# Start of the first FFN: reworked RMS-norm statistics (broadcast sum, ScalarE reciprocal square root with one Newton step, PE warm-up matmuls) and reordered modulation dot products

A Trainium2 kernel in Tile, reviewed for correctness before it was run.

## The reference

~~~python
import jax, jax.numpy as jnp
from jax import lax
import numpy as np
D_MODEL = 1024
BATCH = 1
SEQ = 512
DEPTH = 2
CHUNK = 64
LEFT_CHUNKS = 8
BAND = (LEFT_CHUNKS + 1) * CHUNK
HEAD_DIM = 64
N_HEADS_A = 8
N_HEADS_C = 8
WIDTH_A = N_HEADS_A * HEAD_DIM
WIDTH_C = N_HEADS_C * HEAD_DIM
POOL_WINDOWS = (2, 4, 8, 16)
N_POOL_GROUPS = 4
POOL_GROUP_DIM = 128
WIDTH_B = N_POOL_GROUPS * POOL_GROUP_DIM
REL_CLIP = 128
N_REL = 2 * REL_CLIP + 1
N_BRANCHES = 3
D_FF = 2816
Q_BLOCK = 128
N_MOD = 9
EPS = 1e-6
NEG_INF = -1e30
SPLIT_SIZES = (WIDTH_A, WIDTH_A, WIDTH_A, WIDTH_B, WIDTH_C, WIDTH_C, WIDTH_C, N_HEADS_C, N_BRANCHES * D_MODEL)
D_IN = sum(SPLIT_SIZES)
SPLIT_POINTS = tuple(int(p) for p in np.cumsum(SPLIT_SIZES)[:-1])
kernel_name = "hybrid_chunk_causal_encoder"
def rms_norm(x, gain):
    xf = x.astype(jnp.float32)
    y = xf * lax.rsqrt(jnp.mean(xf * xf, axis=-1, keepdims=True) + EPS)
    return (y * gain.astype(jnp.float32)).astype(x.dtype)
def modulate(h, shift, scale):
    return h * (1 + scale[:, None, :]) + shift[:, None, :]
def swiglu(h, w_gate, w_up, w_down):
    return (jax.nn.silu(h @ w_gate) * (h @ w_up)) @ w_down
def chunked_relpos_attention(q, k, v, gq, gk, rel_bias):
    B, S, H, dh = q.shape
    nc = S // CHUNK
    qf = rms_norm(q, gq).astype(jnp.float32) * (dh ** -0.5)
    kf = rms_norm(k, gk).astype(jnp.float32)
    qc = qf.reshape(B, nc, CHUNK, H, dh)
    pad = ((0, 0), (LEFT_CHUNKS * CHUNK, 0), (0, 0), (0, 0))
    kp = jnp.pad(kf, pad).reshape(B, nc + LEFT_CHUNKS, CHUNK, H, dh)
    vp = jnp.pad(v, pad).reshape(B, nc + LEFT_CHUNKS, CHUNK, H, dh)
    band_idx = np.arange(nc)[:, None] + np.arange(LEFT_CHUNKS + 1)[None, :]
    kb = kp[:, band_idx].reshape(B, nc, BAND, H, dh)
    vb = vp[:, band_idx].reshape(B, nc, BAND, H, dh)
    logits = jnp.einsum('bnqhd,bnkhd->bhnqk', qc, kb)
    rel = np.arange(CHUNK)[:, None] + LEFT_CHUNKS * CHUNK - np.arange(BAND)[None, :]
    rel_idx = np.clip(rel, -REL_CLIP, REL_CLIP) + REL_CLIP
    bias = rel_bias[:, rel_idx].astype(jnp.float32)
    valid = np.repeat(band_idx >= LEFT_CHUNKS, CHUNK, axis=1)
    logits = jnp.where(valid[None, None, :, None, :], logits + bias[None, :, None], NEG_INF)
    p = jax.nn.softmax(logits, axis=-1).astype(v.dtype)
    out = jnp.einsum('bhnqk,bnkhd->bnqhd', p, vb)
    return out.reshape(B, S, H * dh)
def multiscale_pool(u, w_pool, pool_scale):
    B, S, _ = u.shape
    uf = u.astype(jnp.float32)
    cs = jnp.concatenate([jnp.zeros((B, 1, WIDTH_B), jnp.float32), jnp.cumsum(uf, axis=1)], axis=1)
    t = jnp.arange(S, dtype=jnp.float32)
    diffs = []
    for g, w in enumerate(POOL_WINDOWS):
        sl = slice(g * POOL_GROUP_DIM, (g + 1) * POOL_GROUP_DIM)
        csg = cs[:, :, sl]
        upper = csg[:, 1:]
        lower = jnp.pad(csg[:, :S + 1 - w], ((0, 0), (w - 1, 0), (0, 0)))
        count = jnp.minimum(t + 1, float(w))[None, :, None]
        diffs.append((upper - lower) / count - uf[:, :, sl])
    d = jnp.stack(diffs, axis=2).astype(u.dtype)
    y = jnp.einsum('bsgc,gce->bsge', d, w_pool).reshape(B, S, WIDTH_B)
    return y * pool_scale
def forgetting_attention(q, k, v, gq, gk, f_logit):
    B, S, H, dh = q.shape
    qf = rms_norm(q, gq).astype(jnp.float32) * (dh ** -0.5)
    kf = rms_norm(k, gk).astype(jnp.float32)
    cum_logf = jnp.cumsum(jax.nn.log_sigmoid(f_logit.astype(jnp.float32)), axis=1)
    cum_k = cum_logf.transpose(0, 2, 1)
    kpos = jnp.arange(S)
    def block(i):
        start = i * Q_BLOCK
        qb = lax.dynamic_slice_in_dim(qf, start, Q_BLOCK, axis=1)
        cq = lax.dynamic_slice_in_dim(cum_k, start, Q_BLOCK, axis=2)
        logits = jnp.einsum('bqhd,bkhd->bhqk', qb, kf) + (cq[..., None] - cum_k[:, :, None, :])
        qpos = start + jnp.arange(Q_BLOCK)
        mask = kpos[None, :] <= qpos[:, None]
        logits = jnp.where(mask[None, None], logits, NEG_INF)
        p = jax.nn.softmax(logits, axis=-1).astype(v.dtype)
        return jnp.einsum('bhqk,bkhd->bqhd', p, v)
    out = lax.map(block, jnp.arange(S // Q_BLOCK))
    return out.transpose(1, 0, 2, 3, 4).reshape(B, S, H * dh)
def hybrid_mixer(h, w_in, qk_gain, rel_bias, forget_bias, w_pool, pool_scale, w_branch, w_out):
    B, S, _ = h.shape
    proj = h @ w_in
    qa, ka, va, ub, qc, kc, vc, f_lin, g_lin = jnp.split(proj, SPLIT_POINTS, axis=-1)
    ha = lambda t: t.reshape(B, S, N_HEADS_A, HEAD_DIM)
    hc = lambda t: t.reshape(B, S, N_HEADS_C, HEAD_DIM)
    ya = chunked_relpos_attention(ha(qa), ha(ka), ha(va), qk_gain[0], qk_gain[1], rel_bias)
    yb = multiscale_pool(ub, w_pool, pool_scale)
    yc = forgetting_attention(hc(qc), hc(kc), hc(vc), qk_gain[2], qk_gain[3], f_lin + forget_bias)
    ys = jnp.stack([ya, yb, yc], axis=2)
    branch = jnp.einsum('bsnw,nwd->bsnd', ys, w_branch)
    gates = jax.nn.sigmoid(g_lin.reshape(B, S, N_BRANCHES, D_MODEL))
    merged = jnp.sum(gates * branch, axis=2)
    return merged @ w_out
def setup_inputs(seed: int = 0) -> dict:
    key = jax.random.key(seed)
    ks = jax.random.split(key, 18)
    nrm = lambda k, shape, s: jax.random.normal(k, shape, jnp.float32) * s
    return {
        "x": nrm(ks[0], (BATCH, SEQ, D_MODEL), 1.0),
        "c": nrm(ks[1], (BATCH, D_MODEL), 1.0),
        "w_ada": nrm(ks[2], (DEPTH, D_MODEL, N_MOD * D_MODEL), 0.5 * D_MODEL ** -0.5),
        "b_ada": nrm(ks[3], (DEPTH, N_MOD * D_MODEL), 0.02),
        "norm_gain": 1.0 + nrm(ks[4], (DEPTH, 3, D_MODEL), 0.05),
        "ffn_w_gate": nrm(ks[5], (DEPTH, 2, D_MODEL, D_FF), D_MODEL ** -0.5),
        "ffn_w_up": nrm(ks[6], (DEPTH, 2, D_MODEL, D_FF), D_MODEL ** -0.5),
        "ffn_w_down": nrm(ks[7], (DEPTH, 2, D_FF, D_MODEL), D_FF ** -0.5),
        "w_in": nrm(ks[8], (DEPTH, D_MODEL, D_IN), D_MODEL ** -0.5),
        "qk_gain": 1.0 + nrm(ks[9], (DEPTH, 4, HEAD_DIM), 0.05),
        "rel_bias": nrm(ks[10], (DEPTH, N_HEADS_A, N_REL), 0.5),
        "forget_bias": 1.0 + 3.0 * jax.random.uniform(ks[11], (DEPTH, N_HEADS_C), jnp.float32),
        "w_pool": nrm(ks[12], (DEPTH, N_POOL_GROUPS, POOL_GROUP_DIM, POOL_GROUP_DIM), POOL_GROUP_DIM ** -0.5),
        "pool_scale": 1.0 + nrm(ks[13], (DEPTH, WIDTH_B), 0.05),
        "w_branch": nrm(ks[14], (DEPTH, N_BRANCHES, WIDTH_A, D_MODEL), WIDTH_A ** -0.5),
        "w_out": nrm(ks[15], (DEPTH, D_MODEL, D_MODEL), D_MODEL ** -0.5),
    }
def reference(x, c, w_ada, b_ada, norm_gain, ffn_w_gate, ffn_w_up, ffn_w_down, w_in, qk_gain,
              rel_bias, forget_bias, w_pool, pool_scale, w_branch, w_out):
    B = x.shape[0]
    c_act = jax.nn.silu(c)
    for l in range(DEPTH):
        mod = (c_act @ w_ada[l] + b_ada[l]).reshape(B, N_MOD, D_MODEL)
        h = modulate(rms_norm(x, norm_gain[l, 0]), mod[:, 0], mod[:, 1])
        x = x + 0.5 * mod[:, 2][:, None, :] * swiglu(h, ffn_w_gate[l, 0], ffn_w_up[l, 0], ffn_w_down[l, 0])
        h = modulate(rms_norm(x, norm_gain[l, 1]), mod[:, 3], mod[:, 4])
        x = x + mod[:, 5][:, None, :] * hybrid_mixer(h, w_in[l], qk_gain[l], rel_bias[l], forget_bias[l],
                                                      w_pool[l], pool_scale[l], w_branch[l], w_out[l])
        h = modulate(rms_norm(x, norm_gain[l, 2]), mod[:, 6], mod[:, 7])
        x = x + 0.5 * mod[:, 8][:, None, :] * swiglu(h, ffn_w_gate[l, 1], ffn_w_up[l, 1], ffn_w_down[l, 1])
    return x
_drawn_inputs = setup_inputs
def setup_inputs(seed=0):
    import zlib
    import numpy as np
    out = dict(_drawn_inputs(seed))
    spreads = {}
    factors = {'norm_gain': 2.765, 'qk_gain': 8.0, 'rel_bias': 4.331, 'pool_scale': 5.154}
    for name, (base, spread) in spreads.items():
        noise = np.random.default_rng([zlib.crc32(name.encode()), seed]).standard_normal(out[name].shape)
        drawn = base * np.exp(spread * noise) if base else spread * noise
        out[name] = __import__('jax').numpy.asarray(drawn.astype(out[name].dtype))
    for name, factor in factors.items():
        out[name] = (out[name] * factor).astype(out[name].dtype)
    return out
~~~

## The kernel before

This version passed the check below.

Parts that the change does not touch are left out, as marked.

~~~python
import contextlib
import numpy as np
import concourse.bass as bass
import concourse.tile as tile
from concourse import mybir
from concourse.masks import make_identity
F32 = mybir.dt.float32
F32R = mybir.dt.float32r
I32 = mybir.dt.int32
AF = mybir.ActivationFunctionType
ALU = mybir.AluOpType
AX = mybir.AxisListType
P = 128
T = 512
D = 1024
KD = D // P
FF = 2816
KF = FF // P
L = 2
H = 8
HD = 64
NT = T // P
EPS = 1e-6
NEG = -1e30
BIG = 3.0e38
WINDOWS = (2, 4, 8, 16)
FVOFF = (0, 128, 384, 768)
FVLEN = 1280
def encoder_kernel(tc, xT, c, w_ada, b_ada, gains, w_gate, w_up, w_down, w_qkv, w_f, w_ubg,
# ... lines 30 to 32 left out
    def open_pool(**kw):
        p = tc.tile_pool(**kw)
        pools.append(p)
        return p.__enter__()
    cp = open_pool(name="consts", bufs=1)
    sb = open_pool(name="sb", bufs=1)
    ps = open_pool(name="ps", bufs=4, space=bass.MemoryType.PSUM)
    dr = open_pool(name="dr", bufs=1, space=bass.MemoryType.DRAM)
    mm = nc.tensor.matmul
    uid = [0]
    NB, NRAW = 17, 2
# ... lines 44 to 46 left out
    def st(shape, dt, tag, bufs):
        return sb.tile(shape, dt, tag=tag, bufs=bufs, name=nm(tag))
    def acc(shape=(P, T)):
        return ps.tile(list(shape), F32, tag="acc", bufs=4, name=nm("acc"))
    def mmt(shape=(P, T)):
        return ps.tile(list(shape), F32, tag="mm", bufs=4, name=nm("mm"))
    def blk(tag, dt=F32R):
        bufs = {"xv": 4, "v2": 4, "b": NB}[tag]
        return st([P, 2, T], dt, tag, bufs)
    def t1(cols=T):
        return st([P, cols], F32, "t1", 2)
    def t2(cols=T):
        return st([P, cols], F32, "t2", 3)
    pe = [0.0]
    tasks = []
    polling = [False]
    class Task:
        def __init__(self, due, fn, group=None):
            self.due, self.fn, self.group = due, fn, group
        def run(self):
            fn, self.fn = self.fn, None
            if fn is not None:
                fn()
    def later(delay, fn, group=None):
        t = Task(pe[0] + delay, fn, group)
        tasks.append(t)
        return t
    def poll(everything=False, group=None):
        if polling[0]:
            return
        polling[0] = True
        while True:
            ready = [t for t in tasks if t.fn is None or everything or t.due <= pe[0]
                     or (group is not None and t.group == group)]
            if not ready:
                break
            t = min(ready, key=lambda z: z.due)
            tasks.remove(t)
            t.run()
        polling[0] = False
    def triple(o, lh, ll, rh, rl, start, stop):
        poll()
        mm(o, lh, rh, start=start, stop=False)
        mm(o, lh, rl, start=False, stop=False)
        mm(o, ll, rh, start=False, stop=stop)
        pe[0] += 3.0 * max(o.shape[-1], 256) / T
    def add_product(o, lefts, rights, start):
        for k, ((lh, ll), (rh, rl)) in enumerate(zip(lefts, rights)):
            poll()
            mm(o, lh, rh, start=start and k == 0, stop=False, skip_group_check=True)
            mm(o, lh, rl, start=False, stop=False, skip_group_check=True)
            mm(o, ll, rh, start=False, stop=k == 3, skip_group_check=True)
            pe[0] += 3.0 * HALF / T
    ident = cp.tile([P, P], F32, name="ident")
    make_identity(nc, ident)
    ones = cp.tile([P, P], F32, name="ones")
    nc.vector.memset(ones, 1.0)
    silc = [st([P, D], F32, "b", NB)]
    sil_dram = dr.tile([1, D], F32, name="sil_dram")
    crow = st([1, D], F32, "b", NB)
    nc.scalar.dma_start(crow, c)
    nc.scalar.activation(crow, crow, AF.Silu)
    x_blocks, squares, crows = [], [], []
    for b in range(4):
        xb = blk("xv", F32)
        nc.sync.dma_start(xb, xT[:, 2 * b:2 * b + 2, :])
        x_blocks.append(xb)
        sq = st([P, 2, T], F32, "wlo" if b else "whi", 3)
        for a in range(2):
            nc.scalar.activation(sq[:, a, :], xb[:, a, :], AF.Square)
        squares.append(sq)
        if b < 2:
            pc = mmt()
            mm(pc, ones[0:1, :], crow[:, b * T:(b + 1) * T], start=True, stop=True)
            crows.append(pc)
    for b, pc in enumerate(crows):
        nc.scalar.copy(silc[0][:, b * T:(b + 1) * T], pc)
    badac = cp.tile([P, L, 9, KD], F32, name="badac")
    nc.sync.dma_start(badac, b_ada)
    gainc = cp.tile([P, L, 3, KD], F32, name="gainc")
    nc.sync.dma_start(gainc, gains)
    qkgc = cp.tile([P, L, 4], F32, name="qkgc")
    psc = cp.tile([P, L, 4], F32, name="psc")
    fbc = cp.tile([H, L], F32, name="fbc")
    icnt = cp.tile([P, 4, 16], F32, name="icnt")
    qg8 = cp.tile([P, L, 4], F32, name="qg8")
    def late_inputs():
        for tile_, src in ((qkgc, qk_gain), (psc, pool_scale), (fbc, fbias), (icnt, inv_cnt)):
            nc.sync.dma_start(tile_, src)
        nc.sync.dma_start(sil_dram, crow)
        nc.vector.tensor_scalar(qg8, qkgc, HD ** -0.5, None, op0=ALU.mult)
    hhi = cp.tile([P, KD, T], F32R, name="hhi")
    hlo = cp.tile([P, KD, T], F32R, name="hlo")
    x_dram = dr.tile([4, P, 2 * T], F32, name="x_dram")
    fv_dram = [dr.tile([H, FVLEN], F32, name=f"fv_dram{l}") for l in range(L)]
    last = {}
    @contextlib.contextmanager
    def after(what):
        if what in last:
            with tc.issue_after(last[what]):
                yield
        else:
            yield
    modc = cp.tile([P, L, 9, KD], F32, name="modc")
    apre = cp.tile([P, L, 3, KD], F32, name="apre")
    def mod_step(l, j, d, tag="raw"):
        raw = st([P, D], F32, tag, {"v2": 4, "raw": NRAW, "b": NB}[tag])
        with after("dma"):
            nc.sync.dma_start(raw, w_ada[l, j, d])
        dot = lambda: mod_dot(raw, l, j, d)
        return dot() if in_start[0] else dot
    def mod_dot(raw, l, j, d):
        m = modc[:, l, j, d:d + 1]
        with after("norm"):
            dot = nc.vector.tensor_tensor_reduce(out=raw, in0=raw, in1=silc[0], scale=1.0,
                                                 scalar=badac[:, l, j, d:d + 1], op0=ALU.mult, op1=ALU.add,
                                                 accum_out=m).ins
        s, kind = divmod(j, 3)
        if kind == 1:
            g = gainc[:, l, s, d:d + 1]
            if in_start[0]:
                nc.scalar.activation(apre[:, l, s, d:d + 1], m, AF.Identity, scale=g, bias=g)
                return dot
            return nc.vector.scalar_tensor_tensor(apre[:, l, s, d:d + 1], m, 1.0, g, op0=ALU.add, op1=ALU.mult).ins
        if kind == 2:
            nc.vector.tensor_scalar(m, m, 0.5, None, op0=ALU.mult)
    mod_queue = [(l, j, d) for l in range(L) for j in range(9) for d in range(KD)][16:]
    mod_ptr = [0]
    in_start = [True]
    mod_credit = [0.0]
    mod_tag = ["v2"]
    loaded = []
    def mod_pop(behind=1):
        mod_flush(behind)
        if mod_ptr[0] < len(mod_queue):
            loaded.append(mod_step(*mod_queue[mod_ptr[0]], mod_tag[0]))
            mod_ptr[0] += 1
    def mod_due(l, j):
        return min(len(mod_queue), (l * 9 + j + 1) * 8 - 16)
    def mod_flush(behind=0):
        while len(loaded) > behind:
            loaded.pop(0)()
    def mod_need(l, j):
        while mod_ptr[0] < mod_due(l, j):
            mod_pop(2)
        while mod_ptr[0] - len(loaded) < mod_due(l, j):
            loaded.pop(0)()
    MOD_RATE = [1.0]
    in_ffn = [True]
    gate = {}
    quiet = [0]
    @contextlib.contextmanager
    def behind(engine):
        if engine in gate:
            with tc.issue_after(gate[engine]):
                yield
        else:
            yield
    def side_work(side=True):
        mod_flush()
        if quiet[0] > 0:
            quiet[0] -= 1
            if quiet[0] == 0:
                gate.clear()
        elif side and in_ffn[0] and mod_tag[0] != "raw":
            mod_credit[0] += MOD_RATE[0]
            while mod_credit[0] >= 1.0:
                mod_credit[0] -= 1.0
                mod_pop()
    def wchunk(src, shape, side=True, spare=None, lo_eng=None):
        lo_eng = lo_eng or nc.vector
        side_work(side)
        raw = st([P] + list(shape), F32, *(("b", NB) if spare else ("raw", NRAW)))
        last["dma"] = nc.sync.dma_start(raw, src).ins
        if spare == "ptb":
            both = st([P, 2] + list(shape), F32R, "ptb", 2)
# ... lines 223 to 226 left out
        else:
            hi = st([P] + list(shape), F32R, "whi", 3)
            lo = st([P] + list(shape), F32R, "wlo", 3)
        with behind("scalar"):
            nc.scalar.copy(hi, raw)
        with behind("vector"):
            lo_eng.tensor_tensor(lo, raw, hi.bitcast(F32), op=ALU.subtract)
        return hi, lo
    def rsqrt_steps(v, n):
        jt = st([P, n], I32, "nt_j", 2)
        nc.vector.tensor_scalar(jt, v.bitcast(I32), -0.5, 1597463007.0, op0=ALU.mult, op1=ALU.add)
        y = jt.bitcast(F32)
        for _ in range(3):
# ... lines 240 to 242 left out
            z = st([P, n], F32, "nt_z", 2)
            nc.vector.tensor_tensor(q, y, y, op=ALU.mult)
            nc.vector.scalar_tensor_tensor(u, q, -0.5, v, op0=ALU.mult, op1=ALU.mult)
            nc.vector.scalar_tensor_tensor(z, u, 1.5, y, op0=ALU.add, op1=ALU.mult)
            y = z
        yield y
    def rsqrt(v, n):
        return list(rsqrt_steps(v, n))[-1]
    def xd(d):
        return x_blocks[d // 2][:, d % 2, :]
    HALF = T // 2
    class Norm:
        def __init__(self, l, s, xtag):
            self.l, self.s, self.xtag = l, s, xtag
            self.ssum = st([P, T], F32, "ssum", 1)
            self.xa = [None] * 4
            self.work = [None, None]
            self.state = [0, 0]
            self.pieces = [[], []]
        def sq(self, d, hs):
# ... lines 263 to 265 left out
            if d == 0:
                nc.scalar.activation(self.ssum[:, cols], x, AF.Square)
            elif d < KD - 1:
                q = t1(T)[:, :n]
                nc.scalar.activation(q, x, AF.Square)
                nc.gpsimd.tensor_tensor(self.ssum[:, cols], self.ssum[:, cols], q, op=ALU.add)
            else:
                self.work[hs] = st([P, 2 * HALF], F32, "strip", 2)
                w = self.work[hs][:, :HALF]
                nc.scalar.activation(w, x, AF.Square)
                nc.vector.tensor_tensor(w, w, self.ssum[:, cols], op=ALU.add)
            if d % 2 == 0 and self.xa[d // 2] is None:
                self.xa[d // 2] = blk(self.xtag, F32)
            nc.scalar.activation(self.xa[d // 2][:, d % 2, cols], x, AF.Identity, scale=apre[:, self.l, self.s, d:d + 1])
        def front(self, hs, bank):
            if self.state[hs] > 0:
                return
            self.state[hs] = 1
            w = self.work[hs]
            pv = bank((P, 2))
            for t in range(2):
                mm(pv[:, t:t + 1], w[:, t * P:(t + 1) * P], ones[:, 0:1], start=True, stop=True)
            v = st([P, 2], F32, "nt_v", 2)
            nc.vector.tensor_scalar(v, pv, 1.0 / D, EPS, op0=ALU.mult, op1=ALU.add)
            r = rsqrt(v, 2)
            for t in range(2):
                nc.vector.tensor_scalar(w[:, HALF + t * P:HALF + (t + 1) * P], ident, r[:, t:t + 1], None, op0=ALU.mult)
        def back(self, hs, bank):
            self.back_start(hs, bank)
            while self.pieces[hs]:
                self.pieces[hs].pop(0)()
        def back_start(self, hs, bank):
# ... lines 298 to 301 left out
            w = self.work[hs]
            rb = bank((P, HALF))
            mm(rb, ones, w[:, HALF:2 * HALF], start=True, stop=True)
            cols = slice(hs * HALF, (hs + 1) * HALF)
            def piece(d):
                b = modc[:, self.l, 3 * self.s, d:d + 1]
                t = self.xa[d // 2][:, d % 2, cols]
                nc.vector.tensor_tensor(t, rb, t, op=ALU.mult)
                hi = hhi[:, d, cols]
                a_ins = nc.scalar.activation(hi, t, AF.Identity, bias=b)
                v_ins = nc.vector.scalar_tensor_tensor(hlo[:, d, cols], t, b, hi.bitcast(F32),
                                                       op0=ALU.add, op1=ALU.subtract)
                gate["scalar"], gate["vector"] = a_ins.ins, v_ins.ins
                last["norm"] = v_ins.ins
            self.pieces[hs] = [lambda d=d: piece(d) for d in range(KD)]
            for d in range(KD):
                later(STEP * d, lambda d=d: self.pieces[hs].pop(0)() if len(self.pieces[hs]) == KD - d else None)
    def split_to(hi, lo, src):
        nc.scalar.copy(hi, src)
        nc.vector.tensor_tensor(lo, src, hi.bitcast(F32), op=ALU.subtract)
    def k_outer(chunk_src, nch, lhs_rhs, before_last=None):
        if before_last is None:
            parts, nheld = [(None, slice(0, T), [acc() for _ in range(4)])], 2
        else:
            parts = [(hs, slice(hs * HALF, (hs + 1) * HALF), [b((P, HALF)) for _ in range(4)])
                     for hs, b in enumerate((mmt, acc))]
            nheld = 3
        def go(part, j, chunks):
# ... lines 330 to 351 left out
        for part in parts:
            for j in range(4):
                go(part, j, held[:-2])
            for j in range(4):
                go(part, j, held[-2:])
                yield j, part[0], part[2][j]
    def residual_tail(d, hs, acc_j, gate, nxt):
        cols = slice(0, T) if hs is None else slice(hs * HALF, (hs + 1) * HALF)
        x = xd(d)[:, cols]
        nc.vector.scalar_tensor_tensor(x, acc_j, gate, x, op0=ALU.mult, op1=ALU.add)
        if nxt is not None:
            nxt.norm.sq(d, hs)
# ... lines 364 to 368 left out
    STEP = 3
    T_FIRST, T_STEP = 40, 16
    FIRST, SECOND = slice(0, HALF), slice(HALF, T)
    def minus(o, a, b):
        nc.vector.tensor_tensor(o, a, b, op=ALU.subtract)
    class Blocks:
        def __init__(self, xa=None, bias=None):
            self.xa, self.bias = xa, bias
            self.full, self.parts = [None] * 4, [None] * 4
# ... lines 378 to 386 left out
        def h(self, q):
            if self.xa is None:
                self.full[q] = blk("v2", F32)
                k = slice(2 * q, 2 * q + 2)
                nc.vector.tensor_tensor(self.full[q], hhi[:, k, :].bitcast(F32), hlo[:, k, :].bitcast(F32), op=ALU.add)
            else:
                self.full[q] = self.xa[q]
                for a in range(2):
                    t = self.full[q][:, a, :]
                    nc.scalar.activation(t, t, AF.Identity, bias=self.bias[:, 2 * q + a:2 * q + a + 1])
        def t1_t3(self, m):
            b1, b2 = self.full[m], self.full[m + 2]
# ... lines 399 to 407 left out
        def operand(self, name):
            if name[0] == "B":
                k0 = 4 * (int(name[1]) - 1)
                cols = (FIRST, SECOND)[int(name[2]) - 1]
                return [(hhi[:, k0 + k, cols], hlo[:, k0 + k, cols]) for k in range(4)]
            q0, cols = {"T1": (0, FIRST), "T3": (0, SECOND), "T4": (2, FIRST), "T2": (2, SECOND)}[name]
            return [tuple(part[:, k % 2, cols] for part in self.parts[q0 + k // 2]) for k in range(4)]
    def seven(srcs, blocks, bank):
        raws = []
        for src in srcs:
            side_work()
            raw = st([P, KD, P], F32, "raw", NRAW)
            last["dma"] = nc.sync.dma_start(raw, src).ins
            raws.append(raw)
        tens = lambda o, a, b, op: nc.vector.tensor_tensor(o, a, b, op=op)
        a11, a12, a21, a22 = raws[0][:, :4], raws[0][:, 4:], raws[1][:, :4], raws[1][:, 4:]
        ah, al = st([P, KD, P], F32R, "whi", 3), st([P, KD, P], F32R, "wlo", 3)
        split_to(ah, al, raws[0])
        bh, bl = st([P, 4, P], F32R, "whi", 3), st([P, 4, P], F32R, "wlo", 3)
        split_to(bh, bl, a22)
        s12, s34 = st([P, 2, 4, P], F32, "v2", 4), st([P, 2, 4, P], F32, "v2", 4)
        tens(s12[:, 0], a21, a22, ALU.add)
        minus(s34[:, 0], a11, a21)
        minus(s12[:, 1], s12[:, 0], a11)
# ... lines 432 to 440 left out
        x, y, w = bank((P, HALF)), bank((P, HALF)), bank((P, HALF))
        c = st([P, 4, HALF], F32, "v2", 4)
        go = lambda o, left, right, start: add_product(o, lefts[left], blocks.operand(right), start)
        go(x, "A11", "B11", True)
        nc.scalar.copy(c[:, 0], x)
        go(y, "A12", "B21", True)
        tens(c[:, 0], y, c[:, 0], ALU.add)
        go(x, "S2", "T2", False)
        nc.scalar.copy(c[:, 1], x)
        go(w, "S1", "T1", True)
        nc.scalar.copy(c[:, 2], w)
        go(x, "S3", "T3", False)
        nc.scalar.copy(c[:, 3], x)
        go(w, "S4", "B22", False)
        tens(c[:, 1], w, c[:, 1], ALU.add)
        tens(c[:, 3], c[:, 2], c[:, 3], ALU.add)
        go(x, "A22", "T4", False)
        return [[c[:, 0:2].rearrange("p a t -> p (a t)")], [x, c[:, 3]]]
    def apply(parts, func, **kw):
        o = t1(T)
        n = T // len(parts)
        for i, p in enumerate(parts):
            nc.scalar.activation(o[:, i * n:(i + 1) * n], p, func, **kw)
        return o
    class Ffn:
# ... lines 466 to 475 left out
        def unit(self, o, w, cols=slice(0, T), ks=range(KD)):
            for k in ks:
                triple(o[:, cols], w[0][:, k, :], w[1][:, k, :], hhi[:, k, cols], hlo[:, k, cols],
                       k == 0, k == KD - 1)
        def act(self, n, pg, pu, sg=None):
            if sg is None:
                sg = apply([pg], AF.Silu)
            pr = t2(T)
            parts = pu if isinstance(pu, list) else [pu]
            m = T // len(parts)
            for i, p in enumerate(parts):
                cols = slice(i * m, (i + 1) * m)
                nc.vector.tensor_tensor(pr[:, cols], p, sg[:, cols], op=ALU.mult)
            a = blk("b")
            split_to(a[:, 0, :], a[:, 1, :], pr)
            return a
        def run(self, nxt):
            l, s, ms = self.l, self.s, self.ms
            in_ffn[0] = True
            mod_tag[0] = "v2"
            parts = ((0, 6), (6, 8), (14, 8))
            for part, (f0, nf) in enumerate(parts):
# ... lines 498 to 503 left out
                elif part == 0:
                    g0, u0, g1 = self.pre
                    pg, pu, pg1 = mmt(), mmt(), mmt()
                    for hs in range(2):
                        self.norm.back(hs, acc if hs else mmt)
                        cols = slice(hs * HALF, (hs + 1) * HALF)
                        if hs == 0:
                            later(FRONT1, lambda: self.norm.front(1, acc))
                            later(BACK1, lambda: self.norm.back(1, acc))
                        for k in range(KD):
                            self.unit(pg, g0, cols, (k,))
# ... lines 515 to 517 left out
                    acts.append(self.act(0, pg, pu))
                    pu1 = mmt()
                    self.unit(pu1, u1)
                    acts.append(self.act(1, pg1, pu1))
# ... lines 522 to 528 left out
                while part and n < nf:
                    both = [apply(p, AF.Silu)
                            for p in seven([w_gate[l, s, f0 + n + i] for i in range(2)], blocks, acc)]
                    ups = seven([w_up[l, s, f0 + n + i] for i in range(2)], blocks, mmt)
                    for i, sg in enumerate(both):
                        acts.append(self.act(n + i, None, ups[i], sg))
                    n += 2
                while n < nf:
                    if self.early is not None:
                        (g, u), self.early = self.early, None
                    else:
                        g, u = self.gate_up(0, f0 + n), self.gate_up(1, f0 + n)
                    pg, pu = mmt(), mmt()
                    self.unit(pg, g)
                    self.unit(pu, u)
                    acts.append(self.act(n, pg, pu))
                    n += 1
                mod_need(l, 3 * ms + 2)
                MOD_RATE[0] = 1.2
                for c0 in (0, T):
                    def src(c):
                        r0 = (f0 + 2 * c) * P
                        return w_down[l, s, r0:r0 + 2 * P, c0:c0 + T].rearrange("(k p) c -> p k c", p=P)
                    def ops(hi, lo, kt, j):
                        return (hi[:, j * P:(j + 1) * P], lo[:, j * P:(j + 1) * P],
                                acts[kt][:, 0, :], acts[kt][:, 1, :])
                    last = part == len(parts) - 1
                    if last and c0 == 0 and nxt is not None:
                        nxt.prefetch("v2")
                        mod_tag[0] = "raw"
                    split = last and c0 > 0
                    hook = None
                    if split:
                        hook = nxt.prefetch_weights if nxt is not None else (lambda: None)
                    for j, hs, o in k_outer(src, nf // 2, ops, hook):
                        d = c0 // P + j
                        residual_tail(d, hs, o, modc[:, l, 3 * ms + 2, d:d + 1], nxt if last else None)
                        if last and nxt is None:
                            cols = slice(0, T) if hs is None else slice(hs * HALF, (hs + 1) * HALF)
                            nc.sync.dma_start(out[:, d, cols], xd(d)[:, cols])
        def start(self):
            l = self.l
            ssum = st([P, T], F32, "ssum", 1)
            tiles = [sq[:, a, :] for sq in squares for a in range(2)]
            fold = nc.vector.tensor_tensor(ssum, tiles[0], tiles[1], op=ALU.add)
            for tile_ in tiles[2:]:
                fold = nc.vector.tensor_tensor(ssum, ssum, tile_, op=ALU.add)
            gate["vector"] = fold.ins
            pv = mmt((P, NT))
            for t in range(NT):
                mm(pv[:, t:t + 1], ssum[:, t * P:(t + 1) * P], ones[:, 0:1], start=True, stop=True)
            with behind("vector"):
                mod_step(l, 0, 0, "v2")
            v = st([P, NT], F32, "nt_v4", 1)
            nc.vector.tensor_scalar(v, pv, 1.0 / D, EPS, op0=ALU.mult, op1=ALU.add)
            r = rsqrt(v, NT)
            dg = st([P, NT, P], F32, "ssum", 1)
            for t in range(NT):
                if t % 2:
                    nc.scalar.activation(dg[:, t, :], ident, AF.Copy, scale=r[:, t:t + 1])
                else:
                    gate["vector"] = nc.vector.tensor_scalar(dg[:, t, :], ident, r[:, t:t + 1], None, op0=ALU.mult).ins
            spread = gate["vector"]
            rb = mmt()
            mm(rb, ones, dg.rearrange("p a b -> p (a b)"), start=True, stop=True)
            pgs = [(acc(), acc()), (acc(), acc()), (mmt(), mmt())]
            with behind("vector"):
                ready = [mod_step(l, 1, 0, "v2")]
            gate.clear()
            def h(d):
                t = t1(T)
                scaled = nc.vector.tensor_tensor(t, rb, xd(d), op=ALU.mult).ins
                a, b = apre[:, l, 0, d:d + 1], modc[:, l, 0, d:d + 1]
                nc.scalar.activation(hhi[:, d, :], t, AF.Identity, scale=a, bias=b)
                tb = mmt()
                nc.scalar.activation(tb, t, AF.Identity, scale=a, bias=b)
                nc.vector.tensor_tensor(hlo[:, d, :], tb, hhi[:, d, :].bitcast(F32), op=ALU.subtract)
                if d + 1 < KD:
                    with tc.issue_after(ready[0]):
                        mod_step(l, 0, d + 1, "v2")
                    with tc.issue_after(scaled):
                        ready[0] = mod_step(l, 1, d + 1, "v2")
            def product(d, w):
                for n in range(3):
                    for which in range(2):
                        i = 3 * which + n
                        triple(pgs[n][which], w[0][:, i, :], w[1][:, i, :], hhi[:, d, :], hlo[:, d, :],
                               d == 0, d == KD - 1)
            for d in range(KD):
                if d == 0:
                    gate["vector"] = spread
                w = wchunk(w_first[d], (6, P), side=False, lo_eng=nc.gpsimd)
                gate.clear()
                h(d)
                product(d, w)
            in_start[0] = False
            self.early = self.gate_up(0, 3), self.gate_up(1, 3)
            late_inputs()
            return [self.act(n, *pgs[n]) for n in range(3)]
    def qkv_chunk(l, col, c, **kw):
        return wchunk(w_qkv[l, 2 * c * P:(2 * c + 2) * P, col * T:(col + 1) * T]
                      .rearrange("(k p) c -> p k c", p=P), (2, T), **kw)
    def proj(l, col, evac, pre=None, norm=None):
        accs = [acc() for _ in range(NT)]
        def three(t, k, hi, lo):
            tk = slice(t * P, (t + 1) * P)
            triple2(accs[t], hhi[:, k, tk], hlo[:, k, tk], hi, lo, k == 0, k == KD - 1)
        if norm is not None:
            for hs in range(2):
                norm.back(hs, mmt)
                if hs == 0:
                    later(FRONT2, lambda: norm.front(1, mmt))
                    later(BACK2, lambda: norm.back(1, mmt))
                both = (2 * hs, 2 * hs + 1)
                for k in range(6):
                    hi, lo = pre[k // 2]
                    for t in both:
                        three(t, k, hi[:, k % 2, :], lo[:, k % 2, :])
                if hs == 0:
                    rest = qkv_chunk(l, col, 3)
                for t in both:
                    for kk in range(2):
                        three(t, 6 + kk, rest[0][:, kk, :], rest[1][:, kk, :])
                    evac(t, accs[t])
                yield
            return
        else:
            for c in range(2):
                hi, lo = qkv_chunk(l, col, c)
                for kk in range(2):
                    for t in range(NT):
                        three(t, 2 * c + kk, hi[:, kk, :], lo[:, kk, :])
                        yield
        held = [(c, *qkv_chunk(l, col, c)) for c in (2, 3)]
        for t in range(NT):
            for c, hi, lo in held:
                for kk in range(2):
# ... lines 666 to 670 left out
    def proj_v(l, col, tag, res):
        vt = [None] * NT
        def evac(t, a):
            b = st([P, H, 2, HD], F32R, tag, 4)
# ... lines 675 to 681 left out
    def proj_qk(l, col, gcol, is_q, res, pre=None, norm=None):
        lows = []
        qs = []
        def evac(t, a):
            if t == 0:
                qs.extend((st([P, NT, T], F32, "ptb", 2), st([P, NT, H], F32, "qss", 1)))
            qn, ss = qs
            nc.scalar.copy(qn[:, t, :], a)
            sq = t2(T)
            nc.scalar.activation(sq, a, AF.Square)
            nc.vector.tensor_reduce(ss[:, t, :], sq.rearrange("p (h d) -> p h d", h=H), axis=AX.X, op=ALU.add)
        yield from proj(l, col, evac, pre, norm)
        qn, ss = qs
        norm_of = {}
        def first():
            v = st([P, NT * H], F32, "nt_v32", 2)
            nc.vector.tensor_scalar(v, ss.rearrange("p t h -> p (t h)"), 1.0 / HD, EPS, op0=ALU.mult, op1=ALU.add)
            norm_of["steps"] = rsqrt_steps(v, NT * H)
            next(norm_of["steps"])
        def step():
            norm_of["r"] = next(norm_of["steps"])
        def scale(t):
            q3 = qn[:, t, :].rearrange("p (h d) -> p h d", h=H)
            r = norm_of["r"][:, t * H:(t + 1) * H].unsqueeze(2).to_broadcast([P, H, HD])
            nc.vector.tensor_tensor(q3, q3, r, op=ALU.mult)
        def turn(p):
            pt = mmt()
            for t in range(NT):
                nc.tensor.transpose(pt[:, t * P:(t + 1) * P], qn[:, t, p * P:(p + 1) * P], ident)
            pe[0] += 2.2
            b = blk("b")
# ... lines 713 to 715 left out
            for odd, (own, other) in enumerate(((first, second), (second, first))):
                dst = b[:, odd, :]
                gc = gcol[own, :]
                nc.scalar.activation(dst[own, :], pt[own, :], AF.Identity, scale=gc)
                low = dst[other, :]
                if is_q:
                    nc.scalar.activation(low, pt[own, :], AF.Identity, scale=gc)
                    nc.gpsimd.memset(lows[p][other, odd, :].bitcast(F32), 0.0)
                    low = lows[p][own, odd, :]
                nc.vector.scalar_tensor_tensor(low, pt[own, :], gc, dst[own, :].bitcast(F32),
                                               op0=ALU.mult, op1=ALU.subtract)
            res.append((b, lows[p]) if is_q else b)
        todo = [first, step, step, step] + [lambda t=t: scale(t) for t in range(NT)]
        todo += [lambda p=p: turn(p) for p in range(4)]
        turns.append(todo)
        for n in range(8):
            later(PACE * n, lambda n=n: todo.pop(0)() if len(todo) == 12 - n else None)
        def ready(p):
            if len(todo) >= 4 - p:
                if heads[0] < (Q_GATE if is_q else K_GATE)[p]:
                    later(8, lambda: ready(p))
                else:
                    while len(todo) >= 4 - p:
                        todo.pop(0)()
        for p in range(4):
            later(TURN + 12 * p, lambda p=p: ready(p))
    turns = []
    heads = [H]
    TURN = 52
    PACE = 5
    Q_GATE, K_GATE = (2, 2, 4, 4), (6, 6, 8, 8)
# ... lines 747 to 750 left out
    def forget(l):
        raw = st([P, KD, H], F32, "wf", 1)
        nc.sync.dma_start(raw, w_f[l])
        f2 = st([P, KD, 40], F32R, "ssum", 1)
        nc.gpsimd.memset(f2.bitcast(F32), 0.0)
        split_to(f2[:, :, :H], f2[:, :, 32:32 + H], raw)
        pf = mmt()
        for k in range(KD):
            poll()
            mm(pf[:40, :], f2[:, k, :], hhi[:, k, :], start=(k == 0), stop=False)
            mm(pf[:40, :], f2[:, k, :], hlo[:, k, :], start=False, stop=(k == KD - 1))
            pe[0] += 2.0
        z = t1(T)[:H, :]
        nc.scalar.copy(z, pf[32:32 + H, :])
        nc.vector.scalar_tensor_tensor(z, pf[:H, :], fbc[:, l:l + 1], z, op0=ALU.add, op1=ALU.add)
        a = t2(T)[:H, :]
        nc.vector.scalar_tensor_tensor(a, z, -1.0, z, op0=ALU.mult, op1=ALU.min)
        nc.scalar.activation(a, a, AF.Exp)
        nc.vector.tensor_scalar(a, a, 1.0, None, op0=ALU.add)
        nc.scalar.activation(a, a, AF.Ln)
        nc.vector.scalar_tensor_tensor(z, z, 0.0, a, op0=ALU.min, op1=ALU.subtract)
        cum = t2(T)[:H, :]
        nc.vector.tensor_tensor_scan(cum, z, z, 0.0, op0=ALU.add, op1=ALU.bypass)
        fv = st([H, 768], F32, "strip", 2)
        fz = st([H, T], F32, "ssum", 1)
        for i in range(NT):
            n = (i + 1) * P
            o = fv[:, FVOFF[i]:FVOFF[i] + n] if i < 3 else fz
            nc.vector.tensor_scalar(o, cum[:, :n], -1.0, cum[:, i * P:i * P + 1], op0=ALU.mult, op1=ALU.add)
        nc.sync.dma_start(fv_dram[l][:, :768], fv)
        nc.sync.dma_start(fv_dram[l][:, 768:], fz)
        yield
    def causal(dg):
        nc.gpsimd.affine_select(dg, dg, pattern=[[-1, P]], base=0, channel_multiplier=1,
                                compare_op=ALU.is_ge, fill=NEG)
    def strip_a(l, h):
# ... lines 787 to 789 left out
        nc.gpsimd.memset(s[0:64, T - 64:T], NEG)
        r = [s[:, T - (i + 1) * P:T] for i in range(NT)]
        yield r
        yield r
        yield r
    def strip_c(l, h):
# ... lines 796 to 801 left out
        yield r
        z = st([P, T], F32, "ssum", 1)
        nc.sync.dma_start(z, fv_dram[l][h:h + 1, 768:].broadcast_to([P, T]))
        yield r
# ... lines 806 to 892 left out
    LAG_T, LAG_V = 30, 14
# ... lines 894 to 1049 left out
    FILL_A, FILL_C = 9.0, 9.0
# ... lines 1051 to 1058 left out
_NAMES = ["xT", "c", "w_ada", "b_ada", "gains", "w_gate", "w_up", "w_down", "w_qkv", "w_f", "w_ubg",
# ... lines 1060 to 1090 left out
def kernel(**inputs):
# ... lines 1092 to 1097 left out
    for name, a in zip(_NAMES, _layout(inputs)):
        arrays[f"in_{name}_dram"] = a
        args.append(nc.dram_tensor(f"in_{name}_dram", a.shape, _mybir.dt.from_np(a.dtype), kind="ExternalInput").ap())
    args.append(nc.dram_tensor("out_0_dram", (P, KD, T), _mybir.dt.from_np(np.dtype("float32")),
# ... lines 1102 to 1108 left out
~~~

## The change

The opening norm should reach its per-token reciprocal root sooner. One matmul against `ones` produces the sum of squares already spread over all partitions. ScalarE seeds the reciprocal square root from it, and VectorE refines the seed with one Newton step straight into the PSUM tile `rb`, which replaces the integer-seeded iteration, the diagonal scaling and the second broadcast matmul. Thirteen small matmuls keep TensorE busy meanwhile. The shift and scale dot products of the next block are placed around the `hlo` subtraction by explicit issue order.

~~~diff
--- before.py
+++ after.py
@@ -100,8 +100,10 @@
     ident = cp.tile([P, P], F32, name="ident")
     make_identity(nc, ident)
     ones = cp.tile([P, P], F32, name="ones")
     nc.vector.memset(ones, 1.0)
+    eps = cp.tile([P, 1], F32, name="eps")
+    nc.vector.memset(eps, EPS)
     silc = [st([P, D], F32, "b", NB)]
     sil_dram = dr.tile([1, D], F32, name="sil_dram")
     crow = st([1, D], F32, "b", NB)
     nc.scalar.dma_start(crow, c)
@@ -169,8 +171,9 @@
                 return dot
             return nc.vector.scalar_tensor_tensor(apre[:, l, s, d:d + 1], m, 1.0, g, op0=ALU.add, op1=ALU.mult).ins
         if kind == 2:
             nc.vector.tensor_scalar(m, m, 0.5, None, op0=ALU.mult)
+        return dot
     mod_queue = [(l, j, d) for l in range(L) for j in range(9) for d in range(KD)][16:]
     mod_ptr = [0]
     in_start = [True]
     mod_credit = [0.0]
@@ -573,51 +576,49 @@
             fold = nc.vector.tensor_tensor(ssum, tiles[0], tiles[1], op=ALU.add)
             for tile_ in tiles[2:]:
                 fold = nc.vector.tensor_tensor(ssum, ssum, tile_, op=ALU.add)
             gate["vector"] = fold.ins
-            pv = mmt((P, NT))
-            for t in range(NT):
-                mm(pv[:, t:t + 1], ssum[:, t * P:(t + 1) * P], ones[:, 0:1], start=True, stop=True)
+            total = mmt()
+            mm(total, ones, ssum, start=True, stop=True)
+            spin = mmt((P, P))
+            for _ in range(13):
+                mm(spin, ones, ident, start=True, stop=True)
             with behind("vector"):
                 mod_step(l, 0, 0, "v2")
-            v = st([P, NT], F32, "nt_v4", 1)
-            nc.vector.tensor_scalar(v, pv, 1.0 / D, EPS, op0=ALU.mult, op1=ALU.add)
-            r = rsqrt(v, NT)
-            dg = st([P, NT, P], F32, "ssum", 1)
-            for t in range(NT):
-                if t % 2:
-                    nc.scalar.activation(dg[:, t, :], ident, AF.Copy, scale=r[:, t:t + 1])
-                else:
-                    gate["vector"] = nc.vector.tensor_scalar(dg[:, t, :], ident, r[:, t:t + 1], None, op0=ALU.mult).ins
-            spread = gate["vector"]
+                mod_step(l, 1, 0, "v2")
+            seed, square = t2(T), t2(T)
+            nc.scalar.activation(seed, total, AF.Abs_reciprocal_sqrt, scale=1.0 / D, bias=eps)
+            gate["scalar"] = nc.scalar.activation(square, seed, AF.Square).ins
+            var = t1(T)
+            nc.vector.tensor_scalar(var, total, 1.0 / D, EPS, op0=ALU.mult, op1=ALU.add)
             rb = mmt()
-            mm(rb, ones, dg.rearrange("p a b -> p (a b)"), start=True, stop=True)
+            nc.vector.scalar_tensor_tensor(var, square, -0.5, var, op0=ALU.mult, op1=ALU.mult)
+            nc.vector.scalar_tensor_tensor(rb, var, 1.5, seed, op0=ALU.add, op1=ALU.mult)
             pgs = [(acc(), acc()), (acc(), acc()), (mmt(), mmt())]
-            with behind("vector"):
-                ready = [mod_step(l, 1, 0, "v2")]
-            gate.clear()
             def h(d):
                 t = t1(T)
                 scaled = nc.vector.tensor_tensor(t, rb, xd(d), op=ALU.mult).ins
                 a, b = apre[:, l, 0, d:d + 1], modc[:, l, 0, d:d + 1]
                 nc.scalar.activation(hhi[:, d, :], t, AF.Identity, scale=a, bias=b)
                 tb = mmt()
                 nc.scalar.activation(tb, t, AF.Identity, scale=a, bias=b)
-                nc.vector.tensor_tensor(hlo[:, d, :], tb, hhi[:, d, :].bitcast(F32), op=ALU.subtract)
-                if d + 1 < KD:
-                    with tc.issue_after(ready[0]):
-                        mod_step(l, 0, d + 1, "v2")
-                    with tc.issue_after(scaled):
-                        ready[0] = mod_step(l, 1, d + 1, "v2")
+                low = lambda: nc.vector.tensor_tensor(hlo[:, d, :], tb, hhi[:, d, :].bitcast(F32), op=ALU.subtract).ins
+                if d + 1 == KD:
+                    low()
+                    return
+                with tc.issue_after(scaled):
+                    shift = mod_step(l, 0, d + 1, "v2")
+                with tc.issue_after(shift):
+                    done = low()
+                with tc.issue_after(done):
+                    mod_step(l, 1, d + 1, "v2")
             def product(d, w):
                 for n in range(3):
                     for which in range(2):
                         i = 3 * which + n
                         triple(pgs[n][which], w[0][:, i, :], w[1][:, i, :], hhi[:, d, :], hlo[:, d, :],
                                d == 0, d == KD - 1)
             for d in range(KD):
-                if d == 0:
-                    gate["vector"] = spread
                 w = wchunk(w_first[d], (6, P), side=False, lo_eng=nc.gpsimd)
                 gate.clear()
                 h(d)
                 product(d, w)
~~~

## The check

The check is the build for the chip, then a run in the instruction-level simulator with its race detector on. The run must end, and the outputs must be finite and agree with the reference within bounds. The ways it can end:

A. it passes
B. a data race: two accesses to the same memory (SBUF, PSUM or DRAM) that nothing orders, a PSUM bank conflict among them
C. a semaphore race: a wait that different increments can meet, or an increment or clear that is not ordered with a wait and can change what the wait sees
D. deadlock or hang: instructions wait on each other for ever, whether the build finds the cycle, the simulator stops, or the run times out
E. NaN or inf turns up in an output or on the way
F. wrong values: finite, but they differ from the reference by more than the check allows
G. a read of memory that was never written or still holds another tile's data, or an access out of bounds
H. the build refuses the kernel: no space, an operand or instruction that the hardware rules do not allow, or a check of the builder such as low-precision accumulation
I. the chip stops the program with an error

## The review, before the run

**The activation function.** `AF.Abs_reciprocal_sqrt` is new to the visible code, and it deserves the least trust. The Trainium skill's ScalarE page warns about `Rsqrt` and `Reciprocal` but does not name this member. If the builder lacks it, the kernel dies at build. If it works, the input is `total/D + EPS`, about 1 and always positive, so no NaN can arise. The bias is a [P,1] fp32 tile, set by `nc.vector.memset(eps, EPS)` before use.

**Newton algebra.** `var` starts as v = total/D + EPS. The next step makes it (y²·−0.5)·v, then `rb` = (var + 1.5)·y, which is y(1.5 − 0.5vy²). This is the correct step. A relative seed error e becomes about 1.5e²: 1e-4 gives 1.5e-8, but a loose 0.8% table would leave about 1e-4. With qk_gain scaled by 8 that could matter, but only if the seed is that poor.

**Broadcast sum.** `mm(total, ones, ssum)` has K=128, M=128, N=512 in fp32, which fills exactly one bank. Every output partition holds the token's sum, so `rb` has the same layout as before.

**PSUM slots, tag "mm", 4 buffers.**
- The first-write order is pc0, pc1, total, spin, rb, tb0, pgs[2][0], pgs[2][1], tb1, and so on.
- `rb` reuses pc0's slot after the copy to `silc`, and tb0 reuses pc1's.
- The two gate/up accumulators take the slots of `total` and `spin`, which are finished by then.
- In steady state rb, two accumulators and one tb make four. Each later tb waits only for the previous `low`. No cycle.

**Bank conflicts.** ScalarE reads `total` for `seed`, and VectorE reads it for `var`, with no data dependence between them. Tile serialises same-bank pairs within a tensor, so this should be ordered. `rb` is written and read by VectorE. The 13 `spin` matmuls are each a complete start/stop group on one engine, nobody reads them, and they use their own bank.

**Written bits.** The accumulators still open with `d == 0` as start, so data left by `total` or `spin` is overwritten. VectorE's fp32 write to `rb` needs no bits.

**SBUF slots.** `seed` and `square` take two of the three t2 slots. `var` takes one of the two t1 slots and is dead once `rb` is written, so `t` for d=1 can use it. `dg` no longer claims the single "ssum" slot. `eps` adds one tiny column while `nt_v4` disappears, so the space is no worse.

**Issue order per block d on VectorE.**
- The order is `scaled`, shift dot (d+1), `low`, scale dot (d+1).
- The shift dot needs its DMA, `silc` and `badac`. Its v2 slot (4 buffers, two per block) was freed by the shift dot two blocks earlier.
- The DMA follows wchunk(d)'s DMA. That needs a raw slot from wchunk(d−2), whose copies do not depend on block d.
- `low` needs `tb` and `hhi`, which need apre(d) and modc(d), both from block d−1. The graph is acyclic.

**Return values.** `mod_dot` now ends with `return dot`, so `shift` is an instruction and not None when kind is 0. In start mode, kind 1 still returns early. Deferred callers discard the result.

**Gates.** At d=0 the gate holds `fold.ins` for vector and the `square` activation for scalar. The first weight split's ScalarE copy therefore follows `square`. Its low half runs on GpSimd, so the vector gate adds no edge there. The squares hold all three wlo slots only until the fold, which does not depend on the weights. `gate.clear()` follows immediately.

**Operands.** Each VectorE instruction here has at most one PSUM input. The SBUF pairs start at partition 0. `bias=eps` passes a whole tile, in the way tiles are passed as operands elsewhere.

No semaphores are written by hand, and nothing new is read before it is written.

A 84%, B 2%, C 1%, D 3%, E 1%, F 3%, G 1%, H 4%, I 1%.

Forecast: A.

## The result

The version passed the check. It also gave the right result on a Trainium2 chip.

## Which parts matter

Each of these was run through the same check:

- the change without its part at lines 577 to 597 (from `pv = mmt((P, NT))`) of the kernel before: passed the check

## Why

**What the runs settle.** The whole change passes the check and gave the right result on a Trainium2 chip. The change with the old statistics put back (lines 577 to 597 of the kernel before) also passes. The new order of the dot products therefore passes under both forms of the statistics. The new statistics with the old `h` were not run.

**PSUM slots.** The tag "mm" has four buffers. First writes come in the order `pc` of b=0, `pc` of b=1, `total`, `spin`, `rb`, `tb` of d=0, then the two accumulators of `(mmt(), mmt())`.
- `rb` and the first `tb` can take the slots of the two `pc` tiles once `nc.scalar.copy(silc[0][:, b * T:(b + 1) * T], pc)` has read them.
- The accumulators can take those of `total` and `spin`. They start with `d == 0` as the start flag, so nothing left in the bank is added.
- From then on `rb`, two accumulators and one `tb` fill all four. The next `tb` waits for the previous `low()`.
- One more long-lived "mm" tile would leave no slot for `tb` (not run).

**Two readers of `total`.** ScalarE reads it for `seed` and VectorE for `var`. The Trainium skill's page "PSUM — Partial Sum Buffer" counts even two reads by different engines as a collision on one bank and quadrant. No data edge joins the two reads. Tile serialises same-bank accesses of two different engines within one tensor, and the race detector found nothing.

**Issue order on VectorE.** For each d before the last, the order is `scaled`, the shift dot of d+1, `low`, the scale dot of d+1.
- Every such edge points from earlier code to later code.
- `low` of d needs `tb`, which needs `apre` and `modc` of d. Those dots are issued in `h(d - 1)`, or before the loop for d=0.
- The "v2" tag has four buffers and each d uses two, so the shift dot of d+1 needs the slot of the shift dot of d−1, which is finished by then.
- Had `low` been placed after a dot whose DMA needed a slot that only `low` frees, the order would have closed a cycle. The dots' tiles and the operands of `low` share no tag.

**`return dot`.** The new order uses `shift = mod_step(l, 0, d + 1, "v2")` as the argument of `tc.issue_after(shift)`. Before the change, kind 0 fell off the end of `mod_dot` and gave None. The added line makes `shift` an instruction. Leaving it out would have passed None to `issue_after` (not run).

**Numbers.** `var` starts as v = total/D + EPS. The first `scalar_tensor_tensor` makes it −0.5·y²·v, and the second writes (var + 1.5)·y into `rb`. That is one Newton step, and it leaves about 1.5e² of a relative seed error e. The signs −0.5 and 1.5 belong together, and the `tensor_scalar` that makes `var` must describe the intended v, because the step moves the result towards the reciprocal root of that v. A wrong v there would leave an error of the order of the mismatch. A small mismatch in the seed's `scale=1.0 / D, bias=eps` alone would add to the seed error e, which the step squares. `square` is taken from `seed`, so the step uses one y throughout.

**Layout.** `mm(total, ones, ssum, start=True, stop=True)` sums over all 128 partitions and puts each token's sum on every output partition. `rb` thus has the [P, T] form that `nc.vector.tensor_tensor(t, rb, xd(d), op=ALU.mult)` expects, without the old diagonal and second matmul.

**Not settled.** The accuracy of `AF.Abs_reciprocal_sqrt` before the Newton step was not measured, and neither was the margin to the bounds. The runs show only that the refined result is good enough. Whether the 13 `spin` matmuls help was not shown either.

## On a chip

The chip run gave the right result, so it settles the outcome of this version beyond the simulator's pass. The Trainium skill's page "ScalarE: Activation LUTs" says each table is built to an error budget of its own, and that a function missing from the active set gives wrong values without a fault. It gives no budget for this function, and no error figure from the chip is shown.

## The review in hindsight

The forecast was right. The deciding step was to count the "mm" slots in the order of first writes and end with "rb, two accumulators and one tb make four", together with following the issue edges and finding them acyclic.

The review also saw that `return dot` is what makes `shift` usable, and that the algebra from `seed` to `rb` is a correct Newton step. It put least trust in the new activation function. The run cleared that point; no line of the code could have, because nothing printed gives the function's error. The review gave that doubt a number, an error of 0.8% becoming about 1e-4, and kept it as a small chance.

For the two readers of `total` it rested on Tile's ordering within a tensor, which is the right ground. No real flaw stands out.

## What to carry to other kernels

When a hand-written issue order is changed, check that each handle passed on is really returned on that path, and that every edge points forward in code order with the slot it needs already freed. When PSUM tiles change within one tag, list first writes in code order and count the tiles that live through the loop against the buffers. When a table function replaces an iteration, work the refinement step out by hand and see that the refinement uses the intended argument, since the result moves towards that one, and that the seed's argument is close to it; the seed's own error needs a run.
